# A change to a kernel

A Trainium2 kernel in Tile for eight cores. Each change is traced through the code before it is run; then its result is given, and at the end why.

## The inputs

From the reference program:

~~~python
D_MODEL = 2048
BATCH = 1
SEQ = 1024
DEPTH = 1
CHUNK = 64
EPS = 1e-6
S5_WIDTH = D_MODEL // 2
S5_GROUP = 16
S5_GROUPS = S5_WIDTH // S5_GROUP
S5_STATE = 64
S5_DT_MIN = 1e-3
S5_DT_MAX = 1e-1
RET_HEADS = 8
RET_WIDTH = D_MODEL // 2
RET_V_HEAD = RET_WIDTH // RET_HEADS
RET_QK_HEAD = RET_V_HEAD // 2
RET_QK = RET_HEADS * RET_QK_HEAD
ROPE_BASE = 10000.0
COL_SIZES = (S5_WIDTH, S5_WIDTH, RET_QK, RET_QK, RET_WIDTH, RET_WIDTH, D_MODEL, D_MODEL)
IN_COLS = 2 * S5_WIDTH + 2 * RET_QK + 2 * RET_WIDTH + 2 * D_MODEL
SPLIT_IDX = (S5_WIDTH,
             2 * S5_WIDTH,
             2 * S5_WIDTH + RET_QK,
             2 * S5_WIDTH + 2 * RET_QK,
             2 * S5_WIDTH + 2 * RET_QK + RET_WIDTH,
             2 * S5_WIDTH + 2 * RET_QK + 2 * RET_WIDTH,
             2 * S5_WIDTH + 2 * RET_QK + 2 * RET_WIDTH + D_MODEL)
kernel_name = "hybrid_s5_retention_gated_block"
_drawn_inputs = setup_float32
def setup_float32(seed: int = 0) -> dict:
    key = jax.random.key(0)
    ks = jax.random.split(key, 20)
    f32 = jnp.float32
    nrm = lambda k, s: jax.random.normal(k, s, f32)
    x = nrm(ks[0], (BATCH, SEQ, D_MODEL))
    norm_pre = 1.0 + 0.01 * nrm(ks[1], (DEPTH, D_MODEL))
    w_in = nrm(ks[2], (DEPTH, D_MODEL, IN_COLS)) * D_MODEL ** -0.5
    lam_re = -0.5 + 0.01 * nrm(ks[3], (DEPTH, S5_GROUPS, S5_STATE))
    lam_im = (math.pi * jnp.arange(S5_STATE, dtype=f32))[None, None, :] + 0.01 * nrm(ks[4], (DEPTH, S5_GROUPS, S5_STATE))
    log_step = jax.random.uniform(ks[5], (DEPTH, S5_GROUPS), f32, math.log(S5_DT_MIN), math.log(S5_DT_MAX))
    s5_b_re = nrm(ks[6], (DEPTH, S5_GROUPS, S5_STATE, S5_GROUP)) * (2 * S5_GROUP) ** -0.5
    s5_b_im = nrm(ks[7], (DEPTH, S5_GROUPS, S5_STATE, S5_GROUP)) * (2 * S5_GROUP) ** -0.5
    s5_c_re = nrm(ks[8], (DEPTH, S5_GROUPS, S5_GROUP, S5_STATE)) * (2 * S5_STATE) ** -0.5
    s5_c_im = nrm(ks[9], (DEPTH, S5_GROUPS, S5_GROUP, S5_STATE)) * (2 * S5_STATE) ** -0.5
    s5_d = nrm(ks[10], (DEPTH, S5_WIDTH))
    w_glu = nrm(ks[11], (DEPTH, S5_WIDTH, S5_WIDTH)) * S5_WIDTH ** -0.5
    b_glu = 0.01 * nrm(ks[12], (DEPTH, S5_WIDTH))
    w_proj_s5 = nrm(ks[13], (DEPTH, S5_WIDTH, D_MODEL)) * S5_WIDTH ** -0.5
    w_proj_ret = nrm(ks[14], (DEPTH, RET_WIDTH, D_MODEL)) * RET_WIDTH ** -0.5
    w_out = nrm(ks[15], (DEPTH, D_MODEL, D_MODEL)) * D_MODEL ** -0.5
    norm_post = 1.0 + 0.01 * nrm(ks[16], (DEPTH, D_MODEL))
    return {"x": x, "norm_pre": norm_pre, "w_in": w_in, "lam_re": lam_re, "lam_im": lam_im,
            "log_step": log_step, "s5_b_re": s5_b_re, "s5_b_im": s5_b_im, "s5_c_re": s5_c_re,
            "s5_c_im": s5_c_im, "s5_d": s5_d, "w_glu": w_glu, "b_glu": b_glu,
            "w_proj_s5": w_proj_s5, "w_proj_ret": w_proj_ret, "w_out": w_out, "norm_post": norm_post}
def setup_float32(seed=0):
    import zlib
    import numpy as np
    out = dict(_drawn_inputs(seed))
    spreads = {}
    factors = {'norm_pre': 10.707,
     'lam_re': 64.0,
     'lam_im': 17.397,
     'log_step': 18.164,
     's5_b_re': 34.561,
     's5_b_im': 33.483,
     's5_c_re': 34.828,
     's5_c_im': 35.524,
     'b_glu': 28.37,
     'norm_post': 46.858}
    for name, (base, spread) in spreads.items():
        noise = np.random.default_rng([zlib.crc32(name.encode()), seed]).standard_normal(out[name].shape)
        drawn = base * np.exp(spread * noise) if base else spread * noise
        out[name] = __import__('jax').numpy.asarray(drawn.astype(out[name].dtype))
    for name, factor in factors.items():
        out[name] = (out[name] * factor).astype(out[name].dtype)
    return out
def setup_inputs():
    return {k: jnp.asarray(v).astype(jnp.bfloat16) for k, v in setup_float32(0).items()}
~~~

## The kernel

This version passes the check below.

~~~python
import math
import numpy as np
import ml_dtypes
import concourse.bass as bass
from concourse import mybir
from concourse.libnrt import CoreAddress, get_dma_mask_from_physical
from concourse.replica_groups import logical_to_physical_core_id
BF = mybir.dt.bfloat16
F32 = mybir.dt.float32
AF = mybir.ActivationFunctionType
OP = mybir.AluOpType
AX = mybir.AxisListType
G8 = [list(range(8))]
CORES = ("core_a", "core_b", "hbm")
EPS = 1e-6
MAGIC = 12582912.0
TWO_PI = 2.0 * math.pi
C1 = 6.28125
C2 = float(np.float32(TWO_PI - 6.28125))
C3 = float(TWO_PI - 6.28125 - C2)
INV2PI = 1.0 / TWO_PI
KV = list(range(9)) + list(range(7, -1, -1))
NK = len(KV)
def input_shard_spec():
    return {
        "x": (None, CORES, None),
        "lam_re": (None, CORES, None),
        "lam_im": (None, CORES, None),
        "log_step": (None, CORES),
        "s5_b_re": (None, CORES, None, None),
        "s5_b_im": (None, CORES, None, None),
        "s5_c_re": (None, CORES, None, None),
        "s5_c_im": (None, CORES, None, None),
        "s5_d": (None, CORES),
        "w_glu": (None, None, CORES),
        "b_glu": (None, CORES),
        "w_proj_s5": (None, None, CORES),
        "w_proj_ret": (None, None, CORES),
        "w_out": (None, None, CORES),
        "norm_post": (None, CORES),
    }
def _consts():
    p = np.arange(128)
    cb = np.zeros((128, 2432), np.float32)
    cb[:, 0:128] = np.eye(128)
    perm = np.zeros((128, 128))
    for base in (0, 64):
        for d in range(32):
            perm[base + d + 32, base + d] = -1.0
            perm[base + d, base + d + 32] = 1.0
    cb[:, 128:256] = perm
    cb[:, 256:384] = 1.0 / 128.0
    inv = 10000.0 ** (-np.arange(0, 64, 2, dtype=np.float64) / 64)
    ang = inv[(p % 32)][:, None] * np.arange(1024)[None, :]
    sc = np.where(p < 64, 1.0, 0.125)[:, None]
    cb[:, 384:1408] = np.cos(ang) * sc
    cb[:, 1408:2432] = np.sin(ang) * sc
    g = np.log1p(-np.exp2(-5.0 - np.arange(8)))
    i = np.arange(128)
    hb = np.zeros((8, 128, 256), np.float32)
    same = (i[:, None] // 64) == (i[None, :] // 64)
    dist = np.abs(i[:, None] - i[None, :])
    keep = same | (i[:, None] < i[None, :])
    for h in range(8):
        hb[h, :, 0:128] = np.where(keep, np.exp(dist * g[h]), 0.0)
        hb[h, :, 128:256] = np.exp((i + 1.0) * g[h])[None, :]
    hf = np.zeros((8, 128, 2), np.float32)
    for h in range(8):
        hf[h, :, 0] = np.exp((127.0 - i) * g[h])
        hf[h, :, 1] = np.exp(128.0 * g[h])
    cf = np.zeros((128, 4 + NK + 128), np.float32)
    cf[:, 0] = np.where(p < 64, math.pi / 2, 0.0)
    cf[:, 1] = np.where(p < 64, 0.0, -math.pi / 2)
    cf[:, 2] = np.where(p < 64, 1.0, -1.0)
    cf[:, 3] = EPS
    cf[:, 4:4 + NK] = np.array(KV)[None, :]
    cf[:, 4 + NK:] = np.arange(128)[None, :]
    bf = ml_dtypes.bfloat16
    cbf = np.concatenate([cb[:, 0:384].astype(bf), cf.view(bf)], axis=1)
    return cbf, cb[:, 384:].astype(bf), hb.astype(bf), hf
def kernel(tc, ins, outs):
    nc = tc.nc
    out = outs[0]
    cb_np, tr_np, hb_np, hf_np = _consts()
    cb_d = nc.inline_tensor(cb_np, name="cst_common")
    hb_d = nc.inline_tensor(hb_np, name="cst_head_b")
    hf_d = nc.inline_tensor(hf_np, name="cst_head_f")
    tr_d = nc.inline_tensor(tr_np, name="cst_trig")
    sy, sc, ve, gp, te = nc.sync, nc.scalar, nc.vector, nc.gpsimd, nc.tensor
    with tc.sbuf_pool(name="sb", bufs=1) as sb, tc.psum_pool(name="ps", bufs=8) as pp:
        cnt = [0]
        TAGS = dict(
            w4=(5, "w_u w_qk w_v w_zs w_zr w_glu w_ps w_pr w_o0 w_o1"),
            w8=(4, "w_gs w_gr g_all0 g_all1 m_all0 m_all1"),
            hT=(4, "hT0 hT1 hT2 hT3 m_all2 m_all3 fa_c fa_d"),
            s4=(7, "bb x_my h_my hT_my ta tb argc kc ct_t st_t vv vt wv ort st trig x_res fa0 fa1 fa2 fa3"),
            s2=(8, "kth kzz kph kphr ktmp snk mt junk2 bba uT qk u2 gT zs_s zr_s qs_ k0 qx pm stb osq gsig kzt cw sw"),
            s1=(3, "wm c_s m0 m1 m2 m3 m4"),
            s1b=(4, "gm f0 f1 f2 f3 f4 ft jk"),
            pz=(5, "qj p_w pj_w kt zr yr ys"),
        )
        tag_of = {n: (t, b) for t, (b, ns) in TAGS.items() for n in ns.split()}
        def S(shape, dt, name):
            cnt[0] += 1
            if name in tag_of:
                t, b = tag_of[name]
                return sb.tile(shape, dt, name="%s_%d" % (name, cnt[0]), tag=t, bufs=b)
            return sb.tile(shape, dt, name=name)
        def bank(dt=F32):
            cnt[0] += 1
            return pp.tile([128, 512] if dt == F32 else [128, 1024], dt, name="b%d" % cnt[0], tag="bank")
        def after(inst, prev):
            tc.add_manual_dep(inst.ins, prev.ins.name, mybir.DependencyInfo(mybir.DependencyClass.Sync, mybir.DependencyReason.DATA), reason="load order")
            return inst
        x_my = S([128, 2048], BF, "x_my")
        for n in range(2):
            sy.dma_start(out=x_my[:, n * 1024:(n + 1) * 1024], in_=ins["x"][0, :, n * 1024:(n + 1) * 1024])
        warm = S([128, 2], F32, "warm")
        ve.memset(warm[:], 1.0)
        sc.activation(out=warm[:, 1:2], in_=warm[:, 0:1], func=AF.Sqrt)
        wm = S([128, 512], BF, "wm")
        gp.memset(wm[:], 0.0)
        NCF = 4 + NK + 128
        cb = S([128, 384 + 2 * NCF], BF, "cb")
        sy.dma_start(out=cb[:], in_=cb_d[:])
        ident, perm, ones = cb[:, 0:128], cb[:, 128:256], cb[:, 256:384]
        cf = cb[:, 384:384 + 2 * NCF].bitcast(F32)
        npre = S([16, 128], BF, "npre")
        sy.dma_start(out=npre[:], in_=ins["norm_pre"][0].rearrange("(k p) -> k p", p=128))
        pid_a = sc.partition_id()
        with tc.manual_schedule(engines={mybir.EngineType.PE, mybir.EngineType.Activation, mybir.EngineType.DVE, mybir.EngineType.SP, mybir.EngineType.Pool}):
            pid = sy.partition_id()
            w = ins["w_in"][0].rearrange("(k p) c -> p k c", p=128)
            w_u = S([128, 16, 128], BF, "w_u")
            w_qk = S([128, 16, 128], BF, "w_qk")
            w_v = S([128, 16, 128], BF, "w_v")
            def load_a(k0_, k1_, engs, pv):
                ks = slice(k0_, k1_)
                engs[0].dma_start(out=w_u[:, ks, :], in_=w[:, ks, bass.ds(pv[0] * 128, 128)])
                for a in range(2):
                    engs[1].dma_start(out=w_qk[:, ks, a * 64:(a + 1) * 64], in_=w[:, ks, bass.ds(pv[1] * 64 + 2048 + a * 512, 64)])
                engs[2].dma_start(out=w_v[:, ks, :], in_=w[:, ks, bass.ds(pv[2] * 128 + 3072, 128)])
            def wcols(name, off, width, dep=None):
                t = S([128, 16, width], BF, name)
                d = sy.dma_start(out=t[:], in_=w[:, :, bass.ds(pid * width + off, width)])
                if dep is not None:
                    after(d, dep)
                return t
            load_a(0, 4, (sc, sc, sy), (pid_a, pid_a, pid))
            lamn = S([8, 4, 64], BF, "lamn")
            lsb = S([128, 8], BF, "lsb")
            sy.dma_start(out=lamn[:, 0, :], in_=ins["lam_re"][0])
            sy.dma_start(out=lamn[:, 2, :], in_=ins["lam_im"][0])
            sy.dma_start(out=lsb[:], in_=ins["log_step"][0:1, :].broadcast_to([128, 8]))
            cn = S([128, 4, 64], BF, "cn")
            sy.dma_start(out=cn[:, 0, :], in_=ins["s5_c_re"][0].rearrange("g h p -> (g h) p"))
            sy.dma_start(out=cn[:, 2, :], in_=ins["s5_c_im"][0].rearrange("g h p -> (g h) p"))
            load_a(4, 8, (sy, sy, sy), (pid, pid, pid))
            bre = S([128, 8, 16], BF, "bre")
            bim = S([128, 8, 16], BF, "bim")
            for t, nm in ((bre, "s5_b_re"), (bim, "s5_b_im")):
                for hf_ in (0, 64):
                    sy.dma_start(out=t[hf_:hf_ + 64], in_=ins[nm][0].rearrange("g p h -> p g h"))
            eps = cf[:, 3:4]
            junk2 = S([128, 1024], BF, "junk2")
            junk = S([128, 1024], BF, "junk2")
            ssq = S([128, 4], F32, "ssq")
            for n in range(2):
                c0 = n * 1024
                sc.activation(out=junk[:, n * 512:(n + 1) * 512], in_=x_my[:, c0:c0 + 512], func=AF.Square, accum_out=ssq[:, n:n + 1])
                ve.scalar_tensor_tensor(out=junk2[:, n * 512:(n + 1) * 512], in0=x_my[:, c0 + 512:c0 + 1024], scalar=1.0, in1=x_my[:, c0 + 512:c0 + 1024],
                                        op0=OP.mult, op1=OP.mult, accum_out=ssq[:, 2 + n:3 + n])
            wb = bank()
            def warm_pe(n):
                for _ in range(n):
                    te.matmul(wb[:], lhsT=wm[:, 0:128], rhs=wm[:], start=True, stop=True)
            warm_pe(8)
            npT = bank(BF)
            te.transpose(out=npT[:, 0:16], in_=npre[:], identity=ident[0:16, 0:16])
            rst = S([128, 3], F32, "rst")
            ve.tensor_reduce(out=rst[:, 0:1], in_=ssq[:], axis=AX.X, op=OP.add)
            gpre = S([128, 16], F32, "gpre")
            ve.tensor_copy(out=gpre[:], in_=npT[:, 0:16])
            sc.activation(out=rst[:, 1:2], in_=rst[:, 0:1], func=AF.Sqrt, bias=eps, scale=1.0 / 2048)
            ve.reciprocal(out=rst[:, 2:3], in_=rst[:, 1:2])
            h_my = S([128, 2048], BF, "h_my")
            hT_my = S([128, 16, 128], BF, "hT_my")
            hTq = [S([128, 4, 1024], BF, "hT%d" % q) for q in range(4)]
            hk = lambda k: hTq[k // 4][:, k % 4, :]
            g_all = [S([128, 8, 512], BF, "g_all%d" % n) for n in range(2)]
            yr_all = [S([128, 8, 512], BF, "yr_all%d" % n) for n in range(2)]
            ys_all = [S([128, 8, 512], BF, "ys_all%d" % n) for n in range(2)]
            PIECES = ((0, 2), (2, 4), (4, 8), (8, 12), (12, 16))
            NP = len(PIECES)
            def scale_h(eng, c0, c1):
                if eng is sc:
                    sc.activation(out=h_my[:, c0:c1], in_=x_my[:, c0:c1], func=AF.Copy, scale=rst[:, 2:3])
                else:
                    ve.tensor_scalar(out=h_my[:, c0:c1], in0=x_my[:, c0:c1], scalar1=rst[:, 2:3], scalar2=None, op0=OP.mult)
            scale_h(ve, 0, 512)
            scale_h(sc, 1024, 1536)
            scale_h(ve, 512, 1024)
            scale_h(sc, 1536, 2048)
            x_res = S([128, 8, 256], BF, "x_res")
            cc_cm = tc.collective(replica_groups=G8, shared_outs=[t[:] for t in hTq + g_all + yr_all + ys_all] + [x_res[:]], sems=NP + 8)
            cc = cc_cm.__enter__()
            evac = []
            for (k0_, k1_) in PIECES:
                nk = k1_ - k0_
                pb = bank(BF)
                for k in range(k0_, k1_):
                    te.transpose(out=pb[:, (k - k0_) * 128:(k - k0_ + 1) * 128], in_=h_my[:, k * 128:(k + 1) * 128], identity=ident)
                evac.append(ve.tensor_tensor(out=hT_my[:, k0_:k1_, :],
                                             in0=pb[:, 0:nk * 128].rearrange("p (k t) -> p k t", t=128),
                                             in1=gpre[:, k0_:k1_].unsqueeze(2).broadcast_to([128, nk, 128]), op=OP.mult))
            def send_piece(i, dep=None):
                k0_, k1_ = PIECES[i]
                inc = 0
                first = len(cc.triggers)
                for k in range(k0_, k1_):
                    inc += cc.remote_dma_broadcast_einops(
                        hk(k).rearrange("p (r t) -> p r t", r=8), hT_my[:, k, :],
                        remote_sem=cc.sems[i], repeat="R p f -> S p R f", local_sem=cc.sems[NP + 6])
                if dep is not None:
                    after(cc.triggers[first], dep)
                cc.wait_inc(cc.sems[i], inc, acquire=[hTq[k0_ // 4][:, k0_ % 4:(k0_ % 4) + k1_ - k0_, :]])
            for i in range(3):
                send_piece(i)
            load_a(8, 12, (sy, sy, sy), (pid, pid, pid))
            load_a(12, 16, (sy, sy, sy), (pid, pid, pid))
            def gather(slot, dst, src):
                i = cc.remote_dma_broadcast_einops(dst, src, remote_sem=cc.sems[NP + slot], repeat="R p f -> S p R f")
                cc.wait_inc(cc.sems[NP + slot], i, acquire=[dst])
            w_zs = wcols("w_zs", 1024, 128, evac[4])
            dsk = S([16, 128], BF, "dsk")
            sy.dma_start(out=dsk[:], in_=ins["s5_d"][0:1, :].broadcast_to([16, 128]))
            bgl = S([128, 1], BF, "bgl")
            sy.dma_start(out=bgl[:], in_=ins["b_glu"][0].rearrange("(p o) -> p o", o=1))
            hb = S([128, 256], BF, "hb")
            hf = S([128, 2], F32, "hf")
            sy.dma_start(out=hb[:], in_=hb_d[bass.ds(pid, 1)].rearrange("o p c -> (o p) c"))
            sy.dma_start(out=hf[:], in_=hf_d[bass.ds(pid, 1)].rearrange("o p c -> (o p) c"))
            dmask, xi = hb[:, 0:128], hb[:, 128:256]
            zeta, g128 = hf[:, 0:1], hf[:, 1:2]
            w_zr = wcols("w_zr", 4096, 128)
            w_gs = wcols("w_gs", 5120, 256)
            w_gr = wcols("w_gr", 7168, 256)
            kt = S([128, 8, 128], BF, "kt")
            gp.memset(kt[:], 0.0)
            ub = [bank(), bank()]
            qb = [bank(), bank()]
            vb = [bank(), bank()]
            def group_a(k):
                for j in range(8):
                    mm = te.matmul(ub[j // 4][:, (j % 4) * 128:(j % 4 + 1) * 128],
                              lhsT=hk(k).rearrange("p (c j) -> p c j", j=8)[:, :, j], rhs=w_u[:, k, :],
                              start=(k == 0 and j % 4 == 0), stop=(k == 15), skip_group_check=True)
                for n in range(2):
                    te.matmul(qb[n][:], lhsT=w_qk[:, k, :], rhs=hk(k)[:, n * 512:(n + 1) * 512], start=(k == 0), stop=(k == 15))
                for t in range(8):
                    te.matmul(vb[t // 4][:, (t % 4) * 128:(t % 4 + 1) * 128],
                              lhsT=hk(k)[:, t * 128:(t + 1) * 128], rhs=w_v[:, k, :],
                              start=(k == 0 and t % 4 == 0), stop=(k == 15), skip_group_check=True)
                return mm
            warm_pe(5)
            for k in range(2):
                mm = group_a(k)
            send_piece(3, mm)
            ve.tensor_copy(out=lamn[:].rearrange("g (a b) p -> g a b p", b=2)[:, :, 1, :], in_=lamn[:].rearrange("g (a b) p -> g a b p", b=2)[:, :, 0, :])
            ve.tensor_copy(out=cn[:].rearrange("g (a b) p -> g a b p", b=2)[:, :, 1, :], in_=cn[:].rearrange("g (a b) p -> g a b p", b=2)[:, :, 0, :])
            lamT = bank(BF)
            te.transpose(out=lamT[:, 0:8], in_=lamn[:, 0:2, :].rearrange("g i p -> g (i p)"), identity=ident[0:8, 0:8])
            te.transpose(out=lamT[:, 8:16], in_=lamn[:, 2:4, :].rearrange("g i p -> g (i p)"), identity=ident[0:8, 0:8])
            cT = bank(BF)
            te.transpose(out=cT[:, 0:128], in_=cn[:, 0:2, :].rearrange("g i p -> g (i p)"), identity=ident)
            te.transpose(out=cT[:, 128:256], in_=cn[:, 2:4, :].rearrange("g i p -> g (i p)"), identity=ident)
            for k in range(2, 16):
                mm = group_a(k)
                if k == 3:
                    send_piece(4, mm)
            c_s = S([128, 2, 8, 16], F32, "c_s")
            ve.tensor_scalar(out=c_s[:].rearrange("p a g h -> p (a g h)"), in0=cT[:, 0:256], scalar1=cf[:, 2:3], scalar2=None, op0=OP.mult)
            lam = S([128, 16], F32, "lam")
            ve.tensor_copy(out=lam[:], in_=lamT[:, 0:16])
            lr, li = lam[:, 0:8], lam[:, 8:16]
            sm = S([128, 24, 8], F32, "sm")
            smn = [0]
            def small():
                smn[0] += 1
                return sm[:, smn[0] - 1, :]
            step, z, th = small(), small(), small()
            sc.activation(out=step, in_=lsb[:], func=AF.Exp)
            ve.tensor_tensor(out=z, in0=lr, in1=step, op=OP.mult)
            ang = small()
            ve.tensor_tensor(out=ang, in0=li, in1=step, op=OP.mult)
            def reduce_angle(dst, src, tmp, terms, eng=ve):
                eng.tensor_scalar(out=tmp, in0=src, scalar1=INV2PI, scalar2=MAGIC, op0=OP.mult, op1=OP.add)
                ve.tensor_scalar(out=tmp, in0=tmp, scalar1=-MAGIC, scalar2=None, op0=OP.add)
                cur = src
                for c in terms:
                    ve.scalar_tensor_tensor(out=dst, in0=tmp, scalar=-c, in1=cur, op0=OP.mult, op1=OP.add)
                    cur = dst
                ve.tensor_scalar(out=dst, in0=dst, scalar1=3.1415925, scalar2=-3.1415925, op0=OP.min, op1=OP.max)
            reduce_angle(th, ang, small(), (C1, C2, C3))
            th8 = small()
            t8s = small()
            ve.tensor_scalar(out=t8s, in0=th, scalar1=8.0, scalar2=None, op0=OP.mult)
            reduce_angle(th8, t8s, small(), (C1, C2))
            argc = S([128, 1024], F32, "argc")
            kc = S([128, 1024], F32, "kc")
            ct_t = kc[:].rearrange("p (g c) -> p g c", g=8)
            st_t = argc[:].rearrange("p (g c) -> p g c", g=8)
            gp.tensor_tensor(out=argc[:].rearrange("p (g c) -> p g c", g=8), in0=th8.unsqueeze(2).broadcast_to([128, 8, 128]),
                             in1=cf[:, 4 + NK:].unsqueeze(1).broadcast_to([128, 8, 128]), op=OP.mult)
            gp.tensor_scalar(out=kc[:], in0=argc[:], scalar1=INV2PI, scalar2=MAGIC, op0=OP.mult, op1=OP.add)
            gp.tensor_scalar(out=kc[:], in0=kc[:], scalar1=-MAGIC, scalar2=-TWO_PI, op0=OP.add, op1=OP.mult)
            gp.tensor_tensor(out=argc[:], in0=argc[:], in1=kc[:], op=OP.add)
            f3 = lambda t: t[:].rearrange("p g c -> p (g c)")
            kv = cf[:, 4:4 + NK]
            kvb = kv.unsqueeze(1).broadcast_to([128, 8, NK])
            kth = S([128, 8, NK], F32, "kth")
            kz = S([128, 8, NK], F32, "kzz")
            ve.tensor_tensor(out=kth[:], in0=th.unsqueeze(2).broadcast_to([128, 8, NK]), in1=kvb, op=OP.mult)
            ve.tensor_tensor(out=kz[:], in0=z.unsqueeze(2).broadcast_to([128, 8, NK]), in1=kvb, op=OP.mult)
            kph = S([128, 2, 8, NK], F32, "kph")
            for a in range(2):
                ve.tensor_scalar(out=kph[:, a], in0=kth[:], scalar1=cf[:, a:a + 1], scalar2=None, op0=OP.add)
            kphr = S([128, 2, 8, NK], F32, "kphr")
            ktmp = S([128, 2, 8, NK], F32, "ktmp")
            fl = lambda t: t[:].rearrange("p a g k -> p (a g k)")
            reduce_angle(fl(kphr), fl(kph), fl(ktmp), (C1, C2))
            tn = small()
            sc.activation(out=tn, in_=z, func=AF.Tanh, scale=0.5)
            mag = S([128, 8, NK], F32, "mag")
            sc.activation(out=mag[:], in_=kz[:], func=AF.Exp)
            sn, sh, s2 = small(), small(), small()
            sc.activation(out=sn, in_=th, func=AF.Sin)
            sc.activation(out=sh, in_=th, func=AF.Sin, scale=0.5)
            snk = S([128, 2, 8, NK], F32, "snk")
            sc.activation(out=snk[:], in_=kphr[:], func=AF.Sin)
            r8 = mag[:, :, 8]
            sc.activation(out=kc[:], in_=argc[:], func=AF.Sin, scale=0.5)
            sc.activation(out=argc[:], in_=argc[:], func=AF.Sin, scale=1.0 - 1e-5)
            e_t = S([128, 2, 8, NK], F32, "e_t")
            ve.tensor_tensor(out=e_t[:], in0=snk[:], in1=mag[:].unsqueeze(1).broadcast_to([128, 2, 8, NK]), op=OP.mult)
            E1, E2 = e_t[:, 0], e_t[:, 1]
            em, om = small(), small()
            ve.tensor_scalar(out=om, in0=tn, scalar1=-1.0, scalar2=1.0, op0=OP.mult, op1=OP.add)
            ve.reciprocal(out=om, in_=om)
            ve.scalar_tensor_tensor(out=em, in0=tn, scalar=2.0, in1=om, op0=OP.mult, op1=OP.mult)
            mg = small()
            ve.tensor_scalar(out=mg, in0=em, scalar1=1.0, scalar2=None, op0=OP.add)
            ve.tensor_tensor(out=s2, in0=sh, in1=sh, op=OP.mult)
            nr, ni, t0, t1 = small(), small(), small(), small()
            ve.tensor_tensor(out=t0, in0=s2, in1=mg, op=OP.mult)
            ve.scalar_tensor_tensor(out=nr, in0=t0, scalar=-2.0, in1=em, op0=OP.mult, op1=OP.add)
            ve.tensor_tensor(out=ni, in0=sn, in1=mg, op=OP.mult)
            den = small()
            ve.tensor_tensor(out=t0, in0=lr, in1=lr, op=OP.mult)
            ve.tensor_tensor(out=t1, in0=li, in1=li, op=OP.mult)
            ve.tensor_tensor(out=den, in0=t0, in1=t1, op=OP.add)
            ve.reciprocal(out=den, in_=den)
            fr, fi, t2, t3 = small(), small(), small(), small()
            ve.tensor_tensor(out=t0, in0=nr, in1=lr, op=OP.mult)
            ve.tensor_tensor(out=t1, in0=ni, in1=li, op=OP.mult)
            ve.tensor_tensor(out=t0, in0=t0, in1=t1, op=OP.add)
            ve.tensor_tensor(out=fr, in0=t0, in1=den, op=OP.mult)
            ve.tensor_tensor(out=t2, in0=ni, in1=lr, op=OP.mult)
            ve.tensor_tensor(out=t3, in0=nr, in1=li, op=OP.mult)
            ve.tensor_tensor(out=t2, in0=t2, in1=t3, op=OP.subtract)
            ve.tensor_tensor(out=fi, in0=t2, in1=den, op=OP.mult)
            frb = fr.unsqueeze(2).broadcast_to([128, 8, 16])
            fib = fi.unsqueeze(2).broadcast_to([128, 8, 16])
            bb = S([128, 6, 8, 16], F32, "bb")
            ve.tensor_tensor(out=bb[:, 0], in0=bre[:], in1=frb, op=OP.mult)
            ve.tensor_tensor(out=bb[:, 1], in0=bim[:], in1=fib, op=OP.mult)
            ve.tensor_tensor(out=bb[:, 2], in0=bim[:], in1=frb, op=OP.mult)
            ve.tensor_tensor(out=bb[:, 3], in0=bre[:], in1=fib, op=OP.mult)
            ve.tensor_tensor(out=bb[:, 4], in0=bb[:, 0], in1=bb[:, 1], op=OP.subtract)
            ve.tensor_tensor(out=bb[:, 5], in0=bb[:, 2], in1=bb[:, 3], op=OP.add)
            bbr, bbi = bb[:, 4], bb[:, 5]
            bbs = S([128, 8, 16], BF, "bbs")
            ve.tensor_copy(out=bbs[0:64], in_=bbr[0:64])
            ve.tensor_copy(out=bbs[64:128], in_=bbi[64:128])
            def outer(dst, a0, e0, a1, e1, ks, nk, op):
                ta = S([128, 8, nk, 16], F32, "ta")
                tb = S([128, 8, nk, 16], F32, "tb")
                sh4 = [128, 8, nk, 16]
                ve.tensor_tensor(out=ta[:], in0=a0.unsqueeze(2).broadcast_to(sh4), in1=e0[:, :, ks:ks + nk].unsqueeze(3).broadcast_to(sh4), op=OP.mult)
                gp.tensor_tensor(out=tb[:], in0=a1.unsqueeze(2).broadcast_to(sh4), in1=e1[:, :, ks:ks + nk].unsqueeze(3).broadcast_to(sh4), op=OP.mult)
                f4 = lambda t: t[:].rearrange("p g k h -> p (g k h)")
                if op == "sub":
                    ve.tensor_tensor(out=f4(dst), in0=f4(ta), in1=f4(tb), op=OP.subtract)
                else:
                    ve.scalar_tensor_tensor(out=f4(dst), in0=f4(ta), scalar=-1.0, in1=f4(tb), op0=OP.mult, op1=OP.subtract)
            i = cc.remote_dma_broadcast_einops(x_res[:], x_my[:].rearrange("p (s f) -> p s f", s=8), remote_sem=cc.sems[NP + 7], rearrange="R P S F -> S P R F")
            cc.wait_inc(cc.sems[NP + 7], i, acquire=[x_res[:]])
            cc.wait_inc(cc.sems[NP + 6], 16 * gp.remote_dma_broadcast_local_sem_inc, acquire_for_writing=[hT_my[:]], block_collective=True)
            bba = S([128, 8, 8, 16], BF, "bba")
            outer(bba, bbr, E1, bbi, E2, 9, 8, "sub")
            ve.tensor_tensor(out=kc[:], in0=kc[:], in1=kc[:], op=OP.mult)
            ve.tensor_scalar(out=kc[:], in0=kc[:], scalar1=-2.0, scalar2=1.0, op0=OP.mult, op1=OP.add)
            cab = S([128, 8, 9, 16], BF, "cab")
            outer(cab, c_s[:, 0], E1, c_s[:, 1], E2, 0, 9, "sub")
            qj = S([128, 8, 8, 16], BF, "qj")
            outer(qj, c_s[:, 0], E2, c_s[:, 1], E1, 1, 8, "negadd")
            trig = S([128, 2048], BF, "trig")
            sy.dma_start(out=trig[:], in_=tr_d[:])
            cos_t, sin_t = trig[:, 0:1024], trig[:, 1024:2048]
            def evac_a():
                uT = S([128, 8, 8, 16], BF, "uT")
                for n in range(2):
                    sc.copy(out=uT[:, :, n * 4:(n + 1) * 4, :].rearrange("p g j h -> p j g h"),
                            in_=ub[n][:].rearrange("p (j g h) -> p j g h", j=4, g=8))
                qk = S([128, 1024], BF, "qk")
                v_sb = S([128, 8, 128], BF, "v_sb")
                for n in range(2):
                    ve.tensor_copy(out=qk[:, n * 512:(n + 1) * 512], in_=qb[n][:])
                    sc.copy(out=v_sb[:, n * 4:(n + 1) * 4, :].rearrange("p t e -> p (t e)"), in_=vb[n][:])
                return uT, qk, v_sb
            uT, qk, v_sb = evac_a()
            def proj_unit(wt, c0, n):
                b = bank()
                for k in range(16):
                    te.matmul(b[:], lhsT=wt[:, k, c0:c0 + 128], rhs=hk(k)[:, n * 512:(n + 1) * 512], start=(k == 0), stop=(k == 15))
                return b
            zs = S([128, 1024], BF, "zs")
            zr = S([128, 1024], BF, "zr")
            zsg = S([128, 1024], BF, "zs_s")
            zrg = S([128, 1024], BF, "zr_s")
            def silu_unit(wt, t, sg_, n):
                b = proj_unit(wt, 0, n)
                r = slice(n * 512, (n + 1) * 512)
                sc.activation(out=sg_[:, r], in_=b[:], func=AF.Sigmoid)
                ve.tensor_tensor(out=t[:, r], in0=b[:], in1=sg_[:, r], op=OP.mult)
            sg = S([128, 2, 2, 1024], BF, "sg")
            def gate_unit(M, a, n):
                b = proj_unit((w_gs, w_gr)[a], M * 128, n)
                sc.activation(out=sg[:, M, a, n * 512:(n + 1) * 512], in_=b[:], func=AF.Sigmoid)
            silu_unit(w_zs, zs, zsg, 0)
            pTb = bank(BF)
            for g in range(8):
                te.transpose(out=pTb[:, g * 128:(g + 1) * 128], in_=bba[:, g].rearrange("p k h -> p (k h)"), identity=ident)
            u2 = S([128, 8, 128], BF, "u2")
            u2b = bank(BF)
            for g in range(8):
                te.transpose(out=u2b[:, g * 128:(g + 1) * 128], in_=uT[:, g].rearrange("p j h -> p (j h)"), identity=ident)
            mbs = [bank(), bank()]
            for g in range(8):
                te.matmul(mbs[g // 4][0:16, (g % 4) * 128:(g % 4 + 1) * 128], lhsT=bbs[:, g], rhs=cab[:, g, 0:8, :].rearrange("p k h -> p (k h)"),
                          start=True, stop=True, skip_group_check=True)
            rbs = [bank(), bank()]
            for n in range(2):
                te.matmul(rbs[n][:], lhsT=perm, rhs=qk[:, n * 512:(n + 1) * 512], start=True, stop=True)
            p_w = S([128, 8, 2, 64], BF, "p_w")
            pj_w = S([128, 8, 2, 64], BF, "pj_w")
            pT4 = pTb[:].rearrange("p (g a s) -> p g a s", g=8, a=2)
            sc.copy(out=u2[:].rearrange("p g c -> p (g c)"), in_=u2b[:])
            ve.tensor_copy(out=p_w[:], in_=pT4)
            ve.tensor_copy(out=pj_w[:, :, 0, :], in_=pT4[:, :, 1, :])
            ve.tensor_scalar(out=pj_w[:, :, 1, :], in0=pT4[:, :, 0, :], scalar1=-1.0, scalar2=None, op0=OP.mult)
            mt = S([16, 8, 128], BF, "mt")
            ddiag = S([16, 8, 16], F32, "ddiag")
            gp.tensor_tensor(out=ddiag[:], in0=dsk[:].rearrange("p (g h) -> p g h", g=8), in1=ident[0:16, 0:16].unsqueeze(1).broadcast_to([16, 8, 16]), op=OP.mult)
            for hlf in range(2):
                mv = mbs[hlf][0:16, :].rearrange("p (g k) -> p g k", g=4)
                ve.tensor_tensor(out=mt[:, hlf * 4:hlf * 4 + 4, 0:16], in0=mv[:, :, 0:16], in1=ddiag[:, hlf * 4:hlf * 4 + 4, :], op=OP.add)
                sc.copy(out=mt[:, hlf * 4:hlf * 4 + 4, 16:128], in_=mv[:, :, 16:128])
            for s in range(8):
                sy.dma_start(out=kt[s * 16:(s + 1) * 16, :, s * 16:128], in_=mt[:, :, 0:128 - 16 * s])
            qkr = S([128, 1024], BF, "qkr")
            qs = S([128, 1024], BF, "qs_")
            k0 = S([64, 1024], BF, "k0")
            gp.tensor_tensor(out=qs[:], in0=qk[:], in1=cos_t, op=OP.mult)
            for n in range(2):
                r = slice(n * 512, (n + 1) * 512)
                ve.tensor_tensor(out=qkr[:, r], in0=rbs[n][:], in1=sin_t[:, r], op=OP.mult)
                ve.tensor_tensor(out=qkr[:, r], in0=qkr[:, r], in1=qs[:, r], op=OP.add)
            sy.dma_start(out=k0[:], in_=qkr[64:128, :])
            qx = S([64, 8, 128], BF, "qx")
            gp.tensor_tensor(out=qx[:], in0=qkr[0:64, :].rearrange("p (t i) -> p t i", t=8), in1=xi[0:64].unsqueeze(1).broadcast_to([64, 8, 128]), op=OP.mult)
            silu_unit(w_zs, zs, zsg, 1)
            vv = S([128, 8, 128], F32, "vv")
            vt = S([128, 8, 128], F32, "vt")
            wv = S([128, 8, 128], F32, "wv")
            for hlf in range(2):
                s_b, sj_b = bank(), bank()
                for g4 in range(4):
                    g = hlf * 4 + g4
                    te.matmul(s_b[:, g4 * 128:(g4 + 1) * 128], lhsT=p_w[:, g].rearrange("p a s -> p (a s)"), rhs=u2[:, g, :], start=True, stop=True, skip_group_check=True)
                    te.matmul(sj_b[:, g4 * 128:(g4 + 1) * 128], lhsT=pj_w[:, g].rearrange("p a s -> p (a s)"), rhs=u2[:, g, :], start=True, stop=True, skip_group_check=True)
                gs = slice(hlf * 4, hlf * 4 + 4)
                ff = lambda t: t[:, gs].rearrange("p g c -> p (g c)")
                ve.tensor_tensor(out=ff(vv), in0=s_b[:], in1=ff(ct_t), op=OP.mult)
                ve.tensor_tensor(out=ff(vt), in0=sj_b[:], in1=ff(st_t), op=OP.mult)
                gp.tensor_tensor(out=ff(vv), in0=ff(vv), in1=ff(vt), op=OP.add)
            kzb = bank(BF)
            for t in range(7):
                te.transpose(out=kzb[:, t * 64:(t + 1) * 64], in_=qkr[64:128, t * 128:(t + 1) * 128], identity=ident[64:128, 64:128])
            kzt = S([128, 7, 64], BF, "kzt")
            sc.mul(out=kzt[:].rearrange("p t d -> p (t d)"), in_=kzb[:, 0:448], mul=zeta)
            silu_unit_b = proj_unit(w_zr, 0, 0)
            sc.activation(out=zrg[:, 0:512], in_=silu_unit_b[:], func=AF.Sigmoid)
            for g in range(4):
                ve.tensor_tensor_scan(out=wv[:, g, :], data0=r8[:, g:g + 1].broadcast_to([128, 128]), data1=vv[:, g, :], initial=0.0, op0=OP.mult, op1=OP.add)
            cw = S([128, 8, 128], BF, "cw")
            sw = S([128, 8, 128], BF, "sw")
            gp.memset(cw[:, :, 0:1], 0.0)
            gp.memset(sw[:, :, 0:1], 0.0)
            gp.tensor_tensor(out=sw[:, 0:4, 1:128], in0=wv[:, 0:4, 0:127], in1=st_t[:, 0:4, 0:127], op=OP.mult)
            for g in range(4, 8):
                ve.tensor_tensor_scan(out=wv[:, g, :], data0=r8[:, g:g + 1].broadcast_to([128, 128]), data1=vv[:, g, :], initial=0.0, op0=OP.mult, op1=OP.add)
            gp.tensor_tensor(out=sw[:, 4:8, 1:128], in0=wv[:, 4:8, 0:127], in1=st_t[:, 4:8, 0:127], op=OP.mult)
            for q in (0, 4):
                ve.tensor_tensor(out=cw[:, q:q + 4, 1:128], in0=wv[:, q:q + 4, 0:127], in1=ct_t[:, q:q + 4, 0:127], op=OP.mult)
            ve.tensor_tensor(out=zr[:, 0:512], in0=silu_unit_b[:], in1=zrg[:, 0:512], op=OP.mult)
            pm = S([128, 8, 128], BF, "pm")
            for n in range(2):
                sb_ = bank()
                for t4 in range(4):
                    t = n * 4 + t4
                    te.matmul(sb_[:, t4 * 128:(t4 + 1) * 128], lhsT=k0[:, t * 128:(t + 1) * 128], rhs=qkr[0:64, t * 128:(t + 1) * 128], start=True, stop=True, skip_group_check=True)
                ve.tensor_tensor(out=pm[:, n * 4:n * 4 + 4, :], in0=sb_[:].rearrange("p (t i) -> p t i", t=4), in1=dmask.unsqueeze(1).broadcast_to([128, 4, 128]), op=OP.mult)
            st = S([64, 8, 128], F32, "st")
            stb = S([64, 8, 128], BF, "stb")
            for n in range(2):
                kb = bank()
                for t4 in range(4 if n == 0 else 3):
                    t = n * 4 + t4
                    te.matmul(kb[0:64, t4 * 128:(t4 + 1) * 128], lhsT=kzt[:, t, :], rhs=v_sb[:, t, :], start=True, stop=True, skip_group_check=True)
                for t4 in range(4 if n == 0 else 3):
                    t = n * 4 + t4
                    kvt = kb[0:64, t4 * 128:(t4 + 1) * 128]
                    if t == 0:
                        ve.tensor_copy(out=st[:, 1, :], in_=kvt)
                    else:
                        ve.scalar_tensor_tensor(out=st[:, t + 1, :], in0=st[:, t, :], scalar=g128[0:64], in1=kvt, op0=OP.mult, op1=OP.add)
            gp.tensor_copy(out=stb[:, 1:8, :], in_=st[:, 1:8, :])
            silu_unit(w_zr, zr, zrg, 1)
            gT = S([128, 8, 8, 16], BF, "gT")
            for hlf in range(2):
                yb = bank()
                for g4 in range(4):
                    g = hlf * 4 + g4
                    o = yb[:, g4 * 128:(g4 + 1) * 128]
                    te.matmul(o, lhsT=u2[:, g, :], rhs=kt[:, g, :], start=(g4 == 0), stop=False, skip_group_check=True)
                    te.matmul(o, lhsT=cw[:, g, :], rhs=cab[:, g, 1:9, :].rearrange("p k h -> p (k h)"), start=False, stop=False, skip_group_check=True)
                    te.matmul(o, lhsT=sw[:, g, :], rhs=qj[:, g].rearrange("p k h -> p (k h)"), start=False, stop=(g4 == 3), skip_group_check=True)
                sc.activation(out=gT[:, :, hlf * 4:hlf * 4 + 4, :].rearrange("p t g h -> p g t h"),
                              in_=yb[:].rearrange("p (g t h) -> p g t h", g=4, t=8), func=AF.Gelu_apprx_tanh)
            yr = S([128, 1024], BF, "yr")
            osq = S([128, 1024], BF, "osq")
            ort = S([128, 1024], F32, "ort")
            obs = []
            for n in range(2):
                ob = bank()
                for t4 in range(4):
                    t = n * 4 + t4
                    o = ob[:, t4 * 128:(t4 + 1) * 128]
                    te.matmul(o, lhsT=v_sb[:, t, :], rhs=pm[:, t, :], start=(t4 == 0), stop=(t == 0), skip_group_check=True)
                    if t:
                        te.matmul(o, lhsT=stb[:, t, :], rhs=qx[:, t, :], start=False, stop=True, skip_group_check=True)
                obs.append(ob)
            gb = bank(BF)
            gate_b = proj_unit(w_gs, 0, 0)
            for t in range(8):
                te.transpose(out=gb[:, t * 128:(t + 1) * 128], in_=gT[:, t].rearrange("p g h -> p (g h)"), identity=ident)
            g_my = S([128, 1024], BF, "g_my")
            for n in range(2):
                ve.tensor_copy(out=g_my[:, n * 512:(n + 1) * 512].rearrange("p (c t) -> p t c", t=8),
                               in_=gb[:].rearrange("p (t c) -> p t c", t=8)[:, :, n * 64:(n + 1) * 64])
                gather(n, g_all[n][:], g_my[:, n * 512:(n + 1) * 512])
            for n in range(2):
                sc.activation(out=osq[:, n * 512:(n + 1) * 512], in_=obs[n][:], func=AF.Square)
            mbs = [bank(), bank()]
            for n in range(2):
                r = slice(n * 512, (n + 1) * 512)
                te.matmul(mbs[n][:], lhsT=ones, rhs=osq[:, r], start=True, stop=True)
                sc.activation(out=ort[:, r], in_=mbs[n][:], func=AF.Sqrt, bias=eps)
                ve.reciprocal(out=ort[:, r], in_=ort[:, r])
                ve.tensor_tensor(out=ort[:, r], in0=ort[:, r], in1=zr[:, r], op=OP.mult)
                ve.tensor_tensor(out=yr[:, r], in0=obs[n][:], in1=ort[:, r], op=OP.mult)
                gather(2 + n, yr_all[n][:], yr[:, r])
            bglf = S([128, 1], F32, "bglf")
            gp.tensor_copy(out=bglf[:], in_=bgl[:])
            gp.tensor_tensor(out=zs[:], in0=zs[:], in1=g_my[:], op=OP.mult)
            sc.activation(out=sg[:, 0, 0, 0:512], in_=gate_b[:], func=AF.Sigmoid)
            w_glu = S([128, 8, 128], BF, "w_glu")
            sy.dma_start(out=w_glu[:], in_=ins["w_glu"][0].rearrange("(k p) c -> p k c", p=128))
            w_ps = S([128, 8, 256], BF, "w_ps")
            sy.dma_start(out=w_ps[:], in_=ins["w_proj_s5"][0].rearrange("(k p) c -> p k c", p=128))
            w_pr = S([128, 8, 256], BF, "w_pr")
            sy.dma_start(out=w_pr[:], in_=ins["w_proj_ret"][0].rearrange("(k p) c -> p k c", p=128))
            gpost = S([128, 256], BF, "gpost")
            sy.dma_start(out=gpost[:], in_=ins["norm_post"][0:1, :].broadcast_to([128, 256]))
            w_o = []
            for i in range(2):
                w_o.append(S([128, 8, 256], BF, "w_o%d" % i))
                sy.dma_start(out=w_o[i][:], in_=ins["w_out"][0].rearrange("(k p) c -> p k c", p=128)[:, i * 8:(i + 1) * 8, :])
            gate_unit(1, 0, 0)
            gate_unit(0, 1, 0)
            gsig = S([128, 1024], BF, "gsig")
            ys = S([128, 1024], BF, "ys")
            for n in range(2):
                r = slice(n * 512, (n + 1) * 512)
                lb = bank()
                for k in range(8):
                    te.matmul(lb[:], lhsT=w_glu[:, k, :], rhs=g_all[n][:, k, :], start=(k == 0), stop=(k == 7))
                sc.activation(out=gsig[:, r], in_=lb[:], func=AF.Sigmoid, bias=bglf[:])
                ve.tensor_tensor(out=ys[:, r], in0=gsig[:, r], in1=zs[:, r], op=OP.mult)
                gather(4 + n, ys_all[n][:], ys[:, r])
            gate_unit(1, 1, 0)
            cc_cm.__exit__(None, None, None)
            BLK = ((0, 256), (256, 256), (512, 256), (768, 128), (896, 128))
            NB = len(BLK)
            ssa = [S([128, 8, n_ // 128], F32, "ssa%d" % b) for b, (_, n_) in enumerate(BLK)]
            def open_back(m_, f_, blks):
                cm = tc.collective(replica_groups=G8, shared_outs=[t[:] for t in m_ + f_] + [ssa[b][:] for b in blks], sems=3 * len(blks) + 1)
                c = cm.__enter__()
                return cm, c, iter(c.sems[1:]), []
            def close_back():
                cc.wait_inc(cc.sems[0], len(sent) * gp.remote_dma_broadcast_local_sem_inc, acquire_for_writing=sent, block_collective=True)
                cc_cm.__exit__(None, None, None)
            def route(src_logical, dst_logical, node):
                sp = logical_to_physical_core_id(src_logical, node)
                dp = logical_to_physical_core_id(dst_logical, node)
                ca = CoreAddress.from_physical(dp)
                return ca.pnc, ca.rid, get_dma_mask_from_physical(sp, dp)
            def to_root(pairs, t0_):
                s_ = next(cc_s)
                for arm in tc.SwitchCoreId([mybir.EngineType.Pool, mybir.EngineType.SP], n=128):
                    r = arm.logical % 8
                    root = arm.logical - r
                    pnc, rid, mask = route(arm.logical, root, arm.node_id_4)
                    if r:
                        for dst, src in pairs:
                            cc.remote_dma(dst[:, r, :], src, remote_sem=s_, pid=pnc, routing_id=rid, dma_engine_mask=mask)
                    else:
                        total = sum(bin(route(root + q, root, arm.node_id_4)[2]).count("1") for q in range(1, 8))
                        rows = [out[0, t0_ + tt * 128:t0_ + (tt + 1) * 128, :].rearrange("p (r c) -> p r c", r=8) for tt in range(len(pairs))]
                        for o, (_, src) in zip(rows, pairs):
                            sy.dma_start(out=o[:, 0, :], in_=src)
                        cc.wait_inc(s_, total * len(pairs), acquire=[d for d, _ in pairs])
                        for o, (dst, _) in zip(rows, pairs):
                            sy.dma_start(out=o[:, 1:8, :], in_=dst[:, 1:8, :])
            def gather2(dst, src, acq):
                s_ = next(cc_s)
                i = cc.remote_dma_broadcast_einops(dst, src, remote_sem=s_, repeat="R p f -> S p R f", local_sem=cc.sems[0])
                sent.append(src)
                cc.wait_inc(s_, i, acquire=[acq])
            def proj(b):
                t0_, TB = BLK[b]
                h_, q0 = t0_ // 512, t0_ % 512
                m = S([128, 2, TB], BF, "m%d" % b)
                for M in range(2):
                    mb = bank()
                    for a, (wt, y) in enumerate(((w_pr, yr_all), (w_ps, ys_all))):
                        for k in range(8):
                            te.matmul(mb[:, a * TB:(a + 1) * TB], lhsT=wt[:, k, M * 128:(M + 1) * 128], rhs=y[h_][:, k, q0:q0 + TB],
                                      start=(k == 0 and a == 0), stop=(k == 7), skip_group_check=True)
                    gm = S([128, 2, TB], BF, "gm")
                    for a in range(2):
                        ve.tensor_tensor(out=gm[:, a], in0=mb[:, a * TB:(a + 1) * TB], in1=sg[:, M, 1 - a, t0_:t0_ + TB], op=OP.mult)
                    ve.tensor_tensor(out=m[:, M, :], in0=gm[:, 0], in1=gm[:, 1], op=OP.add)
                gather2(m_all[b].rearrange("p r m t -> p r (m t)"), m[:].rearrange("p m t -> p (m t)"), m_all[b])
            def final(b):
                t0_, TB = BLK[b]
                obs_ = [bank() for _ in range(TB // 128)]
                for t, ob in enumerate(obs_):
                    for k in range(16):
                        te.matmul(ob[:, 0:256], lhsT=m_all[b][:, k // 2, k % 2, t * 128:(t + 1) * 128], rhs=w_o[k // 8][:, k % 8, :],
                                  start=(k == 0), stop=(k == 15))
                return b, obs_
            def squares(fin):
                b, obs_ = fin
                ss = S([128, len(obs_)], F32, "ss%d" % b)
                for t, ob in enumerate(obs_):
                    jk = S([128, 256], BF, "jk")
                    sc.activation(out=jk[:], in_=ob[:, 0:256], func=AF.Square, accum_out=ss[:, t:t + 1])
                gather2(ssa[b][:], ss[:], ssa[b][:])
            def finish(fin):
                b, obs_ = fin
                t0_, TB = BLK[b]
                NT = TB // 128
                rs = S([128, 3, NT], F32, "rs%d" % b)
                ve.tensor_reduce(out=rs[:, 0, :], in_=ssa[b][:].rearrange("p r t -> p t r"), axis=AX.X, op=OP.add)
                sc.activation(out=rs[:, 1, :], in_=rs[:, 0, :], func=AF.Sqrt, bias=eps, scale=1.0 / 2048)
                ve.reciprocal(out=rs[:, 2, :], in_=rs[:, 1, :])
                pairs = []
                for t in range(NT):
                    tt = t0_ // 128 + t
                    f = S([128, 256], BF, "f%d" % b)
                    ft = S([128, 256], F32, "ft")
                    ve.scalar_tensor_tensor(out=ft[:], in0=obs_[t][:, 0:256], scalar=rs[:, 2, t:t + 1], in1=gpost[:], op0=OP.mult, op1=OP.mult)
                    ve.tensor_tensor(out=f[:], in0=ft[:], in1=x_res[:, tt, :], op=OP.add)
                    pairs.append((fa[tt], f[:]))
                return pairs, t0_
            m01 = [S([128, 8, 2, 256], BF, "m_all%d" % b) for b in range(2)]
            f01 = [S([128, 8, 256], BF, "fa%d" % b) for b in range(4)]
            cc_cm, cc, cc_s, sent = open_back(m01, f01, (0, 1))
            m_all = [t[:] for t in m01]
            fa = [t[:] for t in f01]
            proj(0)
            proj(1)
            gate_unit(0, 0, 1)
            o0 = final(0)
            squares(o0)
            gate_unit(0, 1, 1)
            o1 = final(1)
            n0 = finish(o0)
            squares(o1)
            to_root(*n0)
            to_root(*finish(o1))
            close_back()
            gate_unit(1, 0, 1)
            gate_unit(1, 1, 1)
            m2 = S([128, 8, 2, 256], BF, "m_all2")
            m3 = S([128, 2, 8, 2, 128], BF, "m_all3")
            f2 = [S([128, 2, 8, 256], BF, "fa_%s" % i) for i in "cd"]
            cc_cm, cc, cc_s, sent = open_back([m2, m3], f2, (2, 3, 4))
            m_all += [m2[:], m3[:, 0], m3[:, 1]]
            fa += [f2[i // 2][:, i % 2] for i in range(4)]
            sc.activation(out=warm[:, 1:2], in_=warm[:, 0:1], func=AF.Sqrt)
            proj(2)
            proj(3)
            proj(4)
            o2 = final(2)
            squares(o2)
            n2 = finish(o2)
            o3 = final(3)
            squares(o3)
            to_root(*n2)
            n3 = finish(o3)
            o4 = final(4)
            squares(o4)
            to_root(*n3)
            to_root(*finish(o4))
            close_back()
~~~

## The check

Each version is built for the chip and then run in the instruction-level simulator with its race detector on. The run must end, and the outputs must be finite and agree with the reference within bounds. A version can fail by a data race, a semaphore race, a deadlock, NaN or inf, wrong values, a read of memory that it has not written, or a refusal by the build. The simulator fills memory that was never written with NaN and refuses most reads of bytes that still belong to an earlier tile. Tile gives a tile its slot at its first write; tiles of one tag take their slots in the order in which the code first writes them, while other ready work may be reordered; a deadlock over slots is found when the kernel is built. The race detector takes semaphore waits and drains, with what follows from them, as order. Queue order serves between TensorE's matmuls and transposes, except in the row-tile case below; on another engine it does not order a compute instruction's write after an earlier compute instruction's read, whatever the distance. It also counts as data races, when nothing orders them, two engines on one PSUM bank and 32-partition quadrant, reads included; two matmuls from different row tiles of one tiling mode into one bank and quadrant; and two Pool instructions in which different Q7 cores both read or both write the same 16 partitions, the cores being counted from each operand's start partition. A wait on an engine's compute instruction covers its earlier compute instructions. Most reads of SBUF or PSUM bytes last written under another tensor's name are refused, padding included.

## Change 1, to the kernel above

~~~diff
--- before.py
+++ after.py
@@ -94,9 +94,9 @@
             w8=(4, "w_gs w_gr g_all0 g_all1 m_all0 m_all1"),
             hT=(4, "hT0 hT1 hT2 hT3 m_all2 m_all3 fa_c fa_d"),
             s4=(7, "bb x_my h_my hT_my ta tb argc kc ct_t st_t vv vt wv ort st trig x_res fa0 fa1 fa2 fa3"),
-            s2=(8, "kth kzz kph kphr ktmp snk mt junk2 bba uT qk u2 gT zs_s zr_s qs_ k0 qx pm stb osq gsig kzt cw sw"),
-            s1=(3, "wm c_s m0 m1 m2 m3 m4"),
-            s1b=(4, "gm f0 f1 f2 f3 f4 ft jk"),
+            s2=(8, "kth kzz kph kphr ktmp snk mt junk2 bba uT qk u2 gT zs_s zr_s qs_ k0 qx pm stb osq gsig kzt cw sw f0 f1 f2 f3 f4 f5 jk"),
+            s1=(3, "wm c_s m0 m1 m2 m3 m4 m5"),
+            s1b=(4, "gm ft"),
             pz=(5, "qj p_w pj_w kt zr yr ys"),
         )
         tag_of = {n: (t, b) for t, (b, ns) in TAGS.items() for n in ns.split()}
@@ -556,10 +556,11 @@
                 ob = bank()
                 for t4 in range(4):
                     t = n * 4 + t4
-                    o = ob[:, t4 * 128:(t4 + 1) * 128]
-                    te.matmul(o, lhsT=v_sb[:, t, :], rhs=pm[:, t, :], start=(t4 == 0), stop=(t == 0), skip_group_check=True)
+                    te.matmul(ob[:, t4 * 128:(t4 + 1) * 128], lhsT=v_sb[:, t, :], rhs=pm[:, t, :], start=(t4 == 0), stop=False, skip_group_check=True)
+                for t4 in range(4):
+                    t = n * 4 + t4
                     if t:
-                        te.matmul(o, lhsT=stb[:, t, :], rhs=qx[:, t, :], start=False, stop=True, skip_group_check=True)
+                        te.matmul(ob[:, t4 * 128:(t4 + 1) * 128], lhsT=stb[:, t, :], rhs=qx[:, t, :], start=False, stop=(t4 == 3), skip_group_check=True)
                 obs.append(ob)
             gb = bank(BF)
             gate_b = proj_unit(w_gs, 0, 0)
@@ -611,7 +612,7 @@
                 gather(4 + n, ys_all[n][:], ys[:, r])
             gate_unit(1, 1, 0)
             cc_cm.__exit__(None, None, None)
-            BLK = ((0, 256), (256, 256), (512, 256), (768, 128), (896, 128))
+            BLK = ((0, 256), (256, 256), (512, 128), (640, 128), (768, 128), (896, 128))
             NB = len(BLK)
             ssa = [S([128, 8, n_ // 128], F32, "ssa%d" % b) for b, (_, n_) in enumerate(BLK)]
             def open_back(m_, f_, blks):
@@ -714,25 +715,20 @@
             close_back()
             gate_unit(1, 0, 1)
             gate_unit(1, 1, 1)
-            m2 = S([128, 8, 2, 256], BF, "m_all2")
-            m3 = S([128, 2, 8, 2, 128], BF, "m_all3")
+            m23 = [S([128, 2, 8, 2, 128], BF, "m_all%d" % b) for b in (2, 3)]
             f2 = [S([128, 2, 8, 256], BF, "fa_%s" % i) for i in "cd"]
-            cc_cm, cc, cc_s, sent = open_back([m2, m3], f2, (2, 3, 4))
-            m_all += [m2[:], m3[:, 0], m3[:, 1]]
+            cc_cm, cc, cc_s, sent = open_back(m23, f2, (2, 3, 4, 5))
+            m_all += [m23[i // 2][:, i % 2] for i in range(4)]
             fa += [f2[i // 2][:, i % 2] for i in range(4)]
             sc.activation(out=warm[:, 1:2], in_=warm[:, 0:1], func=AF.Sqrt)
-            proj(2)
-            proj(3)
-            proj(4)
-            o2 = final(2)
-            squares(o2)
-            n2 = finish(o2)
-            o3 = final(3)
-            squares(o3)
-            to_root(*n2)
-            n3 = finish(o3)
-            o4 = final(4)
-            squares(o4)
-            to_root(*n3)
-            to_root(*finish(o4))
+            for b in range(2, 6):
+                proj(b)
+            done = None
+            for b in range(2, 6):
+                o = final(b)
+                squares(o)
+                if done:
+                    to_root(*done)
+                done = finish(o)
+            to_root(*done)
             close_back()
~~~

### Trace

1. Hunks in order.
   - TAGS: `f0`..`f4` and a new `f5`, plus `jk`, move from `s1b` to `s2` (8 slots). `m5` joins `s1`, still 3 slots. `s1b` keeps `gm` and `ft`.
   - `ob` matmuls: the `v_sb`/`pm` products of a bank now all come before the `stb`/`qx` products, and the stop flags change.
   - `BLK`: six blocks, the last four of 128 rows. This touches `ssa%d`, `ss%d`, `rs%d`, `m%d` and `f%d`.
   - Tail: `m_all2` and `m_all3` are both `[128, 2, 8, 2, 128]`. The last collective covers blocks 2 to 5, with four `proj` calls and then a loop of `final`, `squares`, `to_root`, `finish`.

2. Accumulation in `ob`. Does one `start` per bank still give four right column groups? For n=0, t4=0 has `start=True`. By the Trainium skill's PSUM page this clears the has_written bits over the whole bank on the written quadrants. The products for t4=1, 2, 3 find clear bits and overwrite disjoint 128-column ranges. Then t=1, 2, 3 add `stb[:, t, :]` products; t=0 is skipped by `if t:`, so `stb[:, 0, :]` stays unread. For n=1, t=4..7 all receive both products. The stop flag falls on t4=3 only, and the same page says that flag has no effect on the data. Both kinds of product issue on TensorE, which writes in issue order, and the K=64 operands start at partition 0 throughout. The sums are right.

3. Blocks and indices. The starts 512, 640, 768, 896 are multiples of 128 with `h_` = 1 and `q0` = 0, 128, 256, 384, so `y[h_][:, k, q0:q0+128]` stays within 512 columns. In `proj`, `mb` uses columns 0..255. In `final`, `range(TB // 128)` gives one bank per block, with `m_all[b][:, k // 2, k % 2, 0:128]` inside shape `[128, 8, 2, 128]`. For block 5, `tt` = 7 and `fa[7]` is `f2[1][:, 1]`. `m_all` gets indices 2..5 from four views. All are in bounds.

4. Semaphores of the last collective. `sems=3*len(blks)+1` gives 13; `iter(c.sems[1:])` yields 12. The uses are four `gather2` for m, four for ss and four `to_root`: 12. The local count is `len(sent)` = 8 sends, each signalling `cc.sems[0]`, and `close_back` multiplies by that length. The first back collective uses 2+2+2 = 6 of 6. The counts agree.

5. Space, in bytes per partition, with 32-byte padding. Tags: w4 5×4096 = 20480; w8 4×8192 = 32768; hT 32768; s4 7×4608 (`ta` with nk=9) = 32256; s2 8×2048 = 16384; s1 3072; s1b 4096; pz 10240. Sum 152064. Untagged: `yr_all` and `ys_all` 32768; early constants and statistics 3360; S5 constants and head tables 5856; `v_sb`, `zs`, `sg`, `ddiag`, `qkr`, `g_my`, `bglf`, `gpost` 17440. Block statistics were 256+160+160 = 576. Splitting block 2 leaves `ssa` at 256 and adds 32 each for `ss5` and `rs5`, giving 640. The total is 212128, against about 208 KiB = 212992. It fits by that count.

6. The `s2` traffic. The first back collective writes jk, jk, f0, f0, jk, jk, f1, f1: eight tiles. The last writes jk, f2, jk, f3, jk, f4, jk, f5: eight again. Earlier `s2` tiles such as `gsig`, `osq` and `stb` have all their readers before these writes in the code. `f` is written whole (256 columns) before `to_root` reads it. With eight slots, no `f` needs a slot whose last use lies later in the code.

7. The `s1` traffic. `m` is `[128, 2, TB]`, one tile per `proj`, on three slots. Earlier owners `wm` and `c_s` have their readers long before. `m0` and `m1` are sent in the first back collective. Its `close_back` runs `cc.wait_inc(cc.sems[0], ..., acquire_for_writing=sent, block_collective=True)`, with `sent` holding those sources, and that comes before `proj(2)`. So all three slots can be free there.

8. What frees an `m` tile in the last collective? `proj(b)` ends in `gather2(...)`, which broadcasts with `local_sem=cc.sems[0]` and does `sent.append(src)`, src being a view of the whole `m`. The only wait on that local semaphore is in `close_back`, where `acquire_for_writing=sent` names every source. That wait is an access to each `m`, and a tile's release depends on all its accessors. So `m2`, `m3`, `m4` and `m5` are held until `close_back`, the last line of the kernel.

9. Running the new loop `for b in range(2, 6): proj(b)`. b=2: `m2` takes one slot. b=3: `m3` takes the second. b=4: `m4` takes the third. b=5: the first write of `m5`, `ve.tensor_tensor(out=m[:, M, :], ...)` with M=0, needs a fourth slot. The old tail had only `m2`, `m3`, `m4`, exactly three.

10. Can anything free `m2` earlier? The `wait_inc(s_, i, acquire=[acq])` in `gather2` acquires `m_all[b]`, the destination, not the source. The wait that covers the sources comes after `m5` in the code, under `manual_schedule` on all five engines. It also counts eight sends, among them that of `m5` and the `ss` sends that follow `proj(5)`. `m5` waits for the slot of `m2`; that slot waits for `close_back`; `close_back` needs the send of `m5`. The cycle closes.

11. Remaining places. PSUM: one bank per `final` in the last collective, read by `squares` and `finish` of the same block, within eight banks. `hT` slots: four tiles of 8192 bytes as before. `s1b`: `gm` and `ft` of at most 1024 bytes are released by local DVE reads. Nothing else stands out.

12. Weighing. The accumulation, indices, semaphore counts and space close. The slot cycle on tag `s1` does not depend on timing, since four held tiles meet three slots. The forecast is a deadlock over slots, found when the kernel is built, at the first write of `m5`.

Verdict before the run: it deadlocks (chance of passing: 6 in 100).

### Result

The version deadlocked.

~~~text
concourse.bass_interp.DeadlockException: Deadlock detected!
Tile m5_218_2148 (needed by I-2169, InstTensorTensor from kernel.py::665) is waiting for a slot of tag 's1' of pool 'sb' (bufs=3); all of that tag's slots are held by m2_203_2013, m3_208_2058, m4_213_2103.
If the tiles on a line above must be live at the same time, raise bufs= for their tag or give some of them another tag.
Core 0, ins I-2188, InstTensorTensor from kernel.py::664 deadlocked waiting for instruction I-2169, InstTensorTensor from kernel.py::665 to start in instruction I-2188
Core 0, ins I-2189, InstTensorTensor from kernel.py::664 deadlocked waiting for instruction I-2188, InstTensorTensor from kernel.py::664 to start in instruction I-2189
Core 0, ins I-2190, InstTensorTensor from kernel.py::665 deadlocked waiting for instruction I-2188, InstTensorTensor from kernel.py::664 to complete in instruction I-2190
Core 0, ins I-2190, InstTensorTensor from kernel.py::665 deadlocked waiting for instruction I-2189, InstTensorTensor from kernel.py::664 to complete in instruction I-2190
Core 0, ins I-2191, InstRemoteDMABroadcastHostgenTriggerAnt from kernel.py::649 deadlocked waiting for instruction I-2169, InstTensorTensor from kernel.py::665 to complete in instruction I-2191
Core 0, ins I-2191, InstRemoteDMABroadcastHostgenTriggerAnt from kernel.py::649 deadlocked waiting for instruction I-2190, InstTensorTensor from kernel.py::665 to complete in instruction I-2191
Core 0, ins I-2192, InstRemoteWaitInc from kernel.py::651 deadlocked waiting for instruction I-2191, InstRemoteDMABroadcastHostgenTriggerAnt from kernel.py::649 to complete in instruction I-2192
Core 0, ins I-2213, InstRemoteDMABroadcastHostgenTriggerAnt from kernel.py::649 deadlocked waiting for instruction I-2192, InstRemoteWaitInc from kernel.py::651 to start in instruction I-2213
[cut]
~~~

## Trying a fix

Steps 8 to 10 found it: `m5_218_2148` at I-2169 needs a slot of `s1` (bufs=3), held by `m2_203_2013`, `m3_208_2058` and `m4_213_2103`. A fourth slot is needed; `s1b`, now only `gm` and `ft`, can give one of its four.

~~~diff
--- before.py
+++ after.py
@@ -96,6 +96,6 @@
             s4=(7, "bb x_my h_my hT_my ta tb argc kc ct_t st_t vv vt wv ort st trig x_res fa0 fa1 fa2 fa3"),
             s2=(8, "kth kzz kph kphr ktmp snk mt junk2 bba uT qk u2 gT zs_s zr_s qs_ k0 qx pm stb osq gsig kzt cw sw f0 f1 f2 f3 f4 f5 jk"),
-            s1=(3, "wm c_s m0 m1 m2 m3 m4 m5"),
-            s1b=(4, "gm ft"),
+            s1=(4, "wm c_s m0 m1 m2 m3 m4 m5"),
+            s1b=(3, "gm ft"),
             pz=(5, "qj p_w pj_w kt zr yr ys"),
         )
~~~

Four slots hold `m2` to `m5` until `close_back`, so the cycle opens. Both tags have 1024-byte slots, so the total of 212128 stays; a plain fourth slot would make 213152, above about 212,800. `gm` and `ft` need at most one slot each at a time and have three. The remaining risk is a fault in the tail or in `s2`, where `f` and `jk` now live, which the build deadlock hid. Chance of passing: 87 in 100.

The patched version passed the check.

The patched version passed, so four slots in `s1` and three in `s1b` suffice here; it was not run on a chip. The patch cures the fault for the check and keeps the whole change. It gives up one slot of rotation for `gm` and `ft`. Putting `m5` in `s1b` would also give it a slot, untested. No hunk was tested alone.

## Why change 1 failed

The deciding rule is Tile's: a slot is free only after every access to its tile. `acquire_for_writing=sent` in `close_back` is such an access for every `m` source. Before the change, three blocks in the last collective met exactly three slots of `s1`, and the first `close_back` had already covered `m0` and `m1`.

On a chip. The build stops while the instructions are being ordered, so no program exists and nothing reaches a chip.

The trace in hindsight. Steps 8 to 10 decided it, and they hold: the sources last until `close_back`, and no earlier wait releases `m2`. Recounts agree: 12 semaphores of 12 and eight broadcasts on the local semaphore in the last collective, and 152064 bytes of tags. The slot traded between `s1b` and `s1` leaves the total at 212128 against about 212,800. The patched version passed with the `ob` reorder, the new block indices and the `s2` moves unchanged, which bears out steps 2, 3 and 6 for this check. No second fault showed.

To carry over. When a change splits blocks so that more send sources come before one closing `acquire_for_writing` wait, count the source tiles alive until that wait against the `bufs` of their tag.
